# A change to a kernel

A Trainium2 kernel in Tile for eight cores. Each change is traced through the code before it is run; then its result is given, and at the end why.

## The inputs

From the reference program:

~~~python
D_MODEL = 1024
BATCH = 1
SEQ = 1024
DEPTH = 2
HEAD_DIM = 64
M_HEADS = 4
M_DIM = 64
CONV_WIDTH = 4
CHUNK = 128
S_HEADS = 8
S_KV_HEADS = 2
WINDOW = 128
D_HEADS = 4
D_QK = 32
D_V = 64
Q_BLOCK = 128
ROPE_THETA = 10000.0
D_FF = 4 * D_MODEL
EPS = 1e-6
M_WIDTH = M_HEADS * M_DIM
S_WIDTH = S_HEADS * HEAD_DIM
S_KV_WIDTH = S_KV_HEADS * HEAD_DIM
D_QK_WIDTH = D_HEADS * 2 * D_QK
D_WIDTH = D_HEADS * D_V
MIX_WIDTH = M_WIDTH + S_WIDTH + D_WIDTH
SPLIT_SIZES = (M_WIDTH, M_WIDTH, M_WIDTH, M_WIDTH, M_HEADS, M_HEADS,
               S_WIDTH, S_KV_WIDTH, S_KV_WIDTH,
               D_QK_WIDTH, D_QK_WIDTH, D_WIDTH)
IN_WIDTH = sum(SPLIT_SIZES)
kernel_name = 'hybrid_mlstm_swa_diffattn_block'
_drawn_inputs = setup_float32
def setup_float32(seed: int = 0) -> dict:
    key = jax.random.key(0)
    ks = jax.random.split(key, 21)
    f32 = jnp.float32
    def nrm(k, shape, scale):
        return jax.random.normal(k, shape, f32) * scale
    def gain(k, shape):
        return 1.0 + 0.02 * jax.random.normal(k, shape, f32)
    return {
        'x': jax.random.normal(ks[0], (BATCH, SEQ, D_MODEL), f32),
        'w_in': nrm(ks[1], (DEPTH, D_MODEL, IN_WIDTH), D_MODEL ** -0.5),
        'conv_w': nrm(ks[2], (DEPTH, CONV_WIDTH, 2 * M_WIDTH), CONV_WIDTH ** -0.5),
        'conv_b': nrm(ks[3], (DEPTH, 2 * M_WIDTH), 0.01),
        'i_bias': nrm(ks[4], (DEPTH, M_HEADS), 0.1),
        'f_bias': 3.0 + nrm(ks[5], (DEPTH, M_HEADS), 0.5),
        'm_norm_g': gain(ks[6], (DEPTH, M_WIDTH)),
        'sinks': nrm(ks[7], (DEPTH, S_HEADS), 0.5),
        'lam_q1': nrm(ks[8], (DEPTH, D_QK), 0.1),
        'lam_k1': nrm(ks[9], (DEPTH, D_QK), 0.1),
        'lam_q2': nrm(ks[10], (DEPTH, D_QK), 0.1),
        'lam_k2': nrm(ks[11], (DEPTH, D_QK), 0.1),
        'sub_g': gain(ks[12], (DEPTH, D_V)),
        'w_out': nrm(ks[13], (DEPTH, MIX_WIDTH, D_MODEL), MIX_WIDTH ** -0.5),
        'w_up': nrm(ks[14], (DEPTH, D_MODEL, D_FF), D_MODEL ** -0.5),
        'w_down': nrm(ks[15], (DEPTH, D_FF, D_MODEL), D_FF ** -0.5),
        'g_pre_mix': gain(ks[16], (DEPTH, D_MODEL)),
        'g_post_mix': gain(ks[17], (DEPTH, D_MODEL)),
        'g_pre_mlp': gain(ks[18], (DEPTH, D_MODEL)),
        'g_post_mlp': gain(ks[19], (DEPTH, D_MODEL)),
    }
def setup_float32(seed=0):
    import zlib
    import numpy as np
    out = dict(_drawn_inputs(seed))
    spreads = {}
    factors = {'conv_b': 8.0,
     'i_bias': 64.0,
     'm_norm_g': 15.801,
     'sinks': 34.022,
     'sub_g': 13.056,
     'g_post_mix': 2.798,
     'g_pre_mlp': 3.265,
     'g_post_mlp': 3.481}
    for name, (base, spread) in spreads.items():
        noise = np.random.default_rng([zlib.crc32(name.encode()), seed]).standard_normal(out[name].shape)
        drawn = base * np.exp(spread * noise) if base else spread * noise
        out[name] = __import__('jax').numpy.asarray(drawn.astype(out[name].dtype))
    for name, factor in factors.items():
        out[name] = (out[name] * factor).astype(out[name].dtype)
    return out
def setup_inputs():
    return {k: jnp.asarray(v).astype(jnp.bfloat16) for k, v in setup_float32(0).items()}
~~~

## The kernel

This version passes the check below. Parts that the changes do not touch are left out, as marked.

~~~python
import math
from contextlib import ExitStack
import numpy as np
import ml_dtypes
import concourse.bass as bass
import concourse.tile as tile
from concourse import mybir
from concourse.replica_groups import get_cc_xor_peer_info
F32 = mybir.dt.float32
BF = mybir.dt.bfloat16
ACT = mybir.ActivationFunctionType
OP = mybir.AluOpType
AX = mybir.AxisListType
# ... lines 14 to 20 left out
def _tables():
# ... lines 22 to 24 left out
    for d, sc in ((64, 64**-0.5), (64, 1.0), (32, 32**-0.5), (32, 1.0)):
# ... lines 26 to 49 left out
    ctab = np.zeros((8, 4, 24), np.float32)
# ... lines 51 to 67 left out
def kernel(tc, ins, outs):
    nc = tc.nc
    PE, V, S, G = nc.tensor, nc.vector, nc.scalar, nc.gpsimd
    tabs = {k: nc.inline_tensor(v, name=k) for k, v in _tables().items()}
    pid = nc.partition_id()
    with ExitStack() as es:
        cp = es.enter_context(tc.sbuf_pool(name="const", bufs=1))
        wp = es.enter_context(tc.sbuf_pool(name="wts", bufs=10))
        sp = es.enter_context(tc.sbuf_pool(name="work", bufs=1))
# ... lines 77 to 79 left out
        def ps(shape, dt=F32, name="s"):
            return pp.tile(shape, dt, tag="s", name=name, bufs=6)
        def acc(shape, name="acc"):
            return pp.tile(shape, F32, tag="acc", name=name, bufs=2)
# ... lines 84 to 93 left out
        S.dma_start(out=vrow[0:16, :], in_=ins["g_pre_mix"].rearrange("l (a b) -> (l a) b", b=128))
        S.dma_start(out=vrow[16:32, :], in_=ins["g_pre_mlp"].rearrange("l (a b) -> (l a) b", b=128))
        S.dma_start(out=vrow[32:64, :], in_=ins["conv_w"].rearrange("l j (a b) -> (l j a) b", b=128))
        flight = []
        gate = []
        def after(d, what):
            tc.add_manual_dep(d.ins, what.ins.name, mybir.DependencyInfo(mybir.DependencyClass.Sync, mybir.DependencyReason.DATA), reason="load order")
# ... lines 101 to 130 left out
        ctab = load(nc.sync, "ctab", [4, 24], F32, tabs["t_ctab"][bass.ds(pid * 4, 4), :])
# ... lines 132 to 137 left out
        dqp = core2[:, 256:768].rearrange("p (m d) -> p m d", d=64)
        tri, mlt, shb = masks[:, 0:128], masks[:, 128:256], masks[0:64, 256:512]
# ... lines 140 to 143 left out
        G.dma_start(out=gb[:, 0:2], in_=ins["i_bias"].rearrange("l h -> h l"), allow_slow_non_contiguous=True)
        G.dma_start(out=gb[:, 2:4], in_=ins["f_bias"].rearrange("l h -> h l"), allow_slow_non_contiguous=True)
        blk = load(G, "blk", [4, 512], F32, tabs["t_blk"][:, :])
        def bload(q, name, n):
            return load(q, name + "_r", [128, DEPTH * n], BF, ins[name].rearrange("(o l) n -> o (l n)", o=1).to_broadcast([128, DEPTH * n]))
        sinks = bload(G, "sinks", 8)
        lamv = [bload(G, n, 32) for n in ("lam_q1", "lam_k1", "lam_q2", "lam_k2")]
        wffn = {0: [], 1: []}
        def fill():
            for l in range(DEPTH):
                for key in ("A", "B", "E", "C", "D", "O0", "O1"):
# ... lines 155 to 160 left out
        filler = fill()
        ones4 = cp.tile([4, 128], F32, name="ones4")
        V.memset(ones4[:], 1.0)
# ... lines 164 to 169 left out
        one1 = cp.tile([128, 1], F32, name="one1")
        V.memset(one1[:], 1.0)
        hT = cp.tile([128, 8, 136], BF, name="hT")
        gath = cp.tile([128, 8, PW], BF, name="gath")
        gath2 = cp.tile([64, 8, 134], F32, name="gath2")
# ... lines 175 to 178 left out
        G.tensor_copy(x[:], xb[:])
# ... lines 180 to 185 left out
        prevslot = (pid + 7) % 8
        def allgather(dst, src):
            with tc.collective(replica_groups=GROUPS, shared_outs=[dst], sems=1) as cc:
                (recv,) = cc.sems
                inc = cc.remote_dma_broadcast_einops(dst, src, remote_sem=recv, repeat="R p f -> S p R f")
                cc.wait_inc(recv, inc, acquire=[dst])
        vcol = cp.tile([128, 64], F32, name="vcol")
        vcolb = cp.tile([128, 32], BF, name="vcolb")
        gbf = cp.tile([4, 4], F32, name="gbf")
        nsink = cp.tile([128, 16], F32, name="nsink")
        lam = cp.tile([128, 2], F32, name="lam")
        def raw_T(xa):
            out = []
            for hf in range(2):
                p = ps([128, 4, 128], BF, name="xT")
                for k in range(4):
                    PE.transpose(p[:, k, :], xa[:, (4 * hf + k) * 128:(4 * hf + k + 1) * 128], idb[:])
# ... lines 203 to 211 stand in the diff
            S.activation(junk[:], xa, ACT.Square, scale=1.0 / 32.0, accum_out=ss[:])
            S.activation(ss[:], ss[:], ACT.Ln, bias=epst[0:P, :])
            return ss
        def expo(src, e, name, P=128):
            r = s2.tile([P, 1], F32, name=name, padded_shape=[128, 1])
            S.activation(r[:], src[:], ACT.Exp, scale=e)
            return r
        def sig_tail(e):
            V.tensor_scalar(e, e, 1e18, None, OP.min)
            S.activation(e, e, ACT.Ln, bias=one1[:])
            S.activation(e, e, ACT.Exp, scale=-1.0)
        def rope_op(d0, d1, src, n, half, c0):
            cs = rope[:, c0:c0 + half].unsqueeze(1).to_broadcast([128, 2 * n, half])
            sn = rope[:, c0 + half:c0 + 2 * half].unsqueeze(1).to_broadcast([128, 2 * n, half])
            t1 = s2.tile([128, n, 2, half], BF, name="rt1", padded_shape=[128, 8, 2, 32])
            t2 = s2.tile([128, n, 2, half], BF, name="rt2", padded_shape=[128, 8, 2, 32])
            s3 = src.rearrange("p (n f) -> p n f", f=half)
            V.tensor_tensor(t1[:].rearrange("p n w f -> p (n w) f"), s3, cs, OP.mult)
            V.tensor_tensor(t2[:].rearrange("p n w f -> p (n w) f"), s3, sn, OP.mult)
            V.tensor_tensor(d0, t1[:, :, 0, :], t2[:, :, 1, :], OP.subtract)
            return V.tensor_tensor(d1, t1[:, :, 1, :], t2[:, :, 0, :], OP.add)
        def warm(n):
            p = ps([128, 512], name="warm")
            for _ in range(n):
# ... lines 236 to 238 left out
        b3 = blk[:].rearrange("p (h t) -> p h t", h=4)
        for l in range(DEPTH):
            W = wmix[l]
            xa = xbf
            warm(9 if l else 2)
            pt = raw_T(xa)
            if l == 0:
                pv = ps([128, 64], BF, name="pv")
# ... lines 247 to 250 left out
            gcol = vcol[:, l * 8:l * 8 + 8]
            gt_ = gain_T(pt, gcol, hT[:, :, 8:136])
# ... lines 253 to 257 left out
            def proj(w, rhs, out):
                for k in range(8):
                    PE.matmul(out, hT[:, k, 8:136], rhs(w, k), start=k == 0, stop=k == 7)
            pay = sp.tile([128, PW], BF, name="pay")
            pA = ps([128, 512])
            proj(W["A"], lambda w, k: w[:, k, :], pA[:])
            zA = sp.tile([128, 256], BF, name="zA")
            S.activation(zA[:], pA[:, 0:256], ACT.Identity, scale=r[:])
            V.memset(pay[:, PV0:PSK].rearrange("p (h d) -> p h d", d=65)[:, :, 64:65], 1.0)
            S.activation(pay[:, PV0:PSK].rearrange("p (h d) -> p h d", d=65)[:, :, 0:64], pA[:, 256:512].rearrange("p (h d) -> p h d", d=64), ACT.Identity, scale=r[:])
            rope_op(dkp[:, :, 0:16], dkp[:, :, 16:32], zA[:], 8, 16, 160)
            prb = ps([128, 128], name="prb")
# ... lines 270 to 273 left out
            if l:
                hpay = sp.tile([128, 8, 3], BF, name="hpay")
                V.tensor_tensor(hpay[:], hT[:, :, 133:136], rb[:, 128:131].unsqueeze(1).to_broadcast([128, 8, 3]), OP.mult)
                allgather(hgath[:], hpay[:].rearrange("p k t -> p (k t)"))
            pB = ps([128, 512])
            proj(W["B"], lambda w, k: w[:, k, :], pB[:])
            zB = sp.tile([128, 128], BF, name="zB")
            S.activation(zB[:], pB[:, 0:128], ACT.Identity, scale=r[:])
            skr = sp.tile([128, 2, 64], BF, name="skr")
            rope_op(skr[:, :, 0:32], skr[:, :, 32:64], zB[:], 2, 32, 64)
# ... lines 284 to 289 stand in the diff
                xsh = sp.tile([3, 1024], BF, name="xsh")
                rh = expo(lnh, -0.5, "rh", 3)
                V.tensor_scalar(xsh[:], xhb[:], rh[:], ctab[0:3, 16:17], OP.mult, OP.mult)
            ptk = ps([128, 5, 128], BF, name="ptk")
            for a in range(4):
                PE.transpose(ptk[:, a, :], dkp[:, 2 * a:2 * a + 2, :].rearrange("p m d -> p (m d)"), idb[:])
            PE.transpose(ptk[:, 4, :], skr[:].rearrange("p h d -> p (h d)"), idb[:])
            S.copy(pay[:, 0:512].rearrange("p (a b) -> p a b", a=4), ptk[:, 0:4, :])
            pk = V.tensor_copy(pay[:, PSK:PSV], ptk[:, 4, :])
            if l:
                with tc.issue_after(pk.ins):
                    pk = V.tensor_scalar(hT[:, :, 5:8], hgath[:, bass.ds(prevslot, 1), :].rearrange("p o (k t) -> p (o k) t", t=3), flag[:], None, OP.mult)
            ownk = sp.tile([128, 512], BF, name="ownk")
            S.activation(ownk[:], ptk[:, 0:4, :].rearrange("p a b -> p (a b)"), ACT.Identity, scale=keep)
            kk = sp.tile([128, 2, 128], BF, name="kk")
            V.tensor_copy(kk[:, 1, :], ptk[:, 4, :])
            allgather(gath[:], pay[:])
            seen = sp.tile([1, 1], BF, name="seen")
            gate.append(G.tensor_copy(seen[:], gath[0:1, 0, 0:1]))
            if l == 0:
                sug = bload(nc.sync, "sub_g", 64)
# ... lines 311 to 319 stand in the diff
                    PE.matmul(pg[:, g, :], W["E"][:, k, 4 * g:4 * g + 4], hT[:, k, 8:136], start=k == 0, stop=k == 7)
            if l == 0:
                with tc.issue_after(dv0.ins):
                    V.tensor_copy(gbf[:], gb[:])
            gz = sp.tile([4, 2, 128], F32, name="gz")
            with tc.issue_after(pk.ins):
                V.tensor_tensor(gz[:], pg[:], rb[0:4, 3:131].unsqueeze(1).to_broadcast([4, 2, 128]), OP.mult)
            iz = sp.tile([4, 128], F32, name="iz")
            V.tensor_scalar(iz[:], gz[:, 0, :], gbf[:, l:l + 1], None, OP.add)
            fz = sp.tile([4, 128], F32, name="fz")
            fzi = V.tensor_scalar(fz[:], gz[:, 1, :], gbf[:, 2 + l:3 + l], None, OP.add)
            fa = sp.tile([4, 128], F32, name="fa")
            S.activation(fa[:], fz[:], ACT.Abs)
            S.activation(fa[:], fa[:], ACT.Exp, scale=-1.0)
            S.activation(fa[:], fa[:], ACT.Ln, bias=one1[0:4, :])
            pE = ps([128, 512], name="pE")
            proj(W["E"], lambda w, k: w[:, k, 8:520].rearrange("p (g i d) -> p i g d", g=2, i=4), pE[:])
            zE = sp.tile([128, 512], BF, name="zE")
            S.activation(zE[:], pE[:], ACT.Identity, scale=r[:])
            if l == 0:
                pth = ps([128, 8, 4], BF, name="pth")
                for k in range(8):
                    PE.transpose(pth[:, k, 0:3], xsh[:, k * 128:(k + 1) * 128], idb[0:3, 0:3])
                V.tensor_tensor(hT[:, :, 5:8], pth[:, :, 0:3], gcol.unsqueeze(2).to_broadcast([128, 8, 3]), OP.mult)
# ... lines 344 to 346 left out
            with tc.issue_after(cui.ins) if l else ExitStack():
              (G if l else V).tensor_tensor(diag[:], idb[:].unsqueeze(1).to_broadcast([128, 16, 128]), vcolb[:, 16 * l:16 * l + 16].unsqueeze(2).to_broadcast([128, 16, 128]), OP.mult)
            for half in range(2):
                pC = ps([128, 2, 256], name="pC")
                for i in range(2):
                    for k in range(8):
                        PE.matmul(pC[:, i, 0:131], W["C"][:, k, (2 * half + i) * 128:(2 * half + i + 1) * 128], hT[:, k, 5:136], start=k == 0, stop=k == 7)
                with tc.issue_after(fzi.ins):
                  zcv = V.tensor_tensor(zc[:, 2 * half:2 * half + 2, 0:131], pC[:, :, 0:131], rb[:].unsqueeze(1).to_broadcast([128, 2, 131]), OP.mult)
            sqp = sp.tile([128, 8, 64], BF, name="sqp")
            with tc.issue_after(zcv.ins):
                rsq = rope_op(sqp[:, :, 0:32], sqp[:, :, 32:64], zE[:], 8, 32, 0)
            lf = sp.tile([4, 128], F32, name="lf")
            with tc.issue_after(rsq.ins):
                V.scalar_tensor_tensor(lf[:], fz[:], 0.0, fa[:], OP.min, OP.subtract)
            bb = sp.tile([4, 128], F32, name="bb")
            V.tensor_tensor_scan(bb[:], ones4[:], lf[:], 0.0, OP.mult, OP.add)
            aa = sp.tile([4, 128], F32, name="aa")
            V.tensor_tensor(aa[:], iz[:], bb[:], OP.subtract)
            Mp = sp.tile([4, 128], BF, name="Mp")
            V.tensor_tensor_scan(Mp[:], ones4[:], aa[:], -3e38, OP.mult, OP.max)
            nb = sp.tile([4, 128], F32, name="nb")
            S.mul(nb[:], bb[:], -1.0)
            bdM = sp.tile([4, 4, 128], BF, name="bdM", tag="n2")
            V.scalar_tensor_tensor(bdM[:], b3, -1.0, Mp[:].unsqueeze(1).to_broadcast([4, 4, 128]), OP.mult, OP.mult)
            pc = ps([128, 4, 128], name="pc")
            for a in range(4):
# ... lines 374 to 382 stand in the diff
            pts = ps([128, 4, 128], BF, name="pts")
            for i in range(4):
                PE.transpose(pts[:, i, :], sqp[:, 2 * i:2 * i + 2, :].rearrange("p g d -> p (g d)"), idb[:])
            S.copy(qz1[0:64, 0], ptd[0:64])
            S.copy(qz1[64:128, 1], ptd[64:128])
            q3 = V.tensor_copy(qzs[0:64, 0], pts[0:64])
            V.tensor_copy(qzs[64:128, 1], pts[64:128])
            ec = sp.tile([128, 4, 128], F32, name="ec", tag="m2")
            S.activation(ec[:], pc[:], ACT.Exp, scale=-1.0)
            clamp = V.tensor_scalar(ec[:], ec[:], 1e18, None, OP.min)
            S.activation(ec[:], ec[:], ACT.Ln, bias=one1[:])
            S.activation(ec[:], ec[:], ACT.Exp, scale=-1.0)
            prev = sp.tile([128, 128], BF, name="prev")
            with tc.issue_after(clamp.ins):
                V.tensor_copy(kk[:, 0, :], gath[:, bass.ds(prevslot, 1), PSK:PSV].rearrange("p o f -> p (o f)"))
                nsx = V.tensor_copy(prev[:], gath[:, bass.ds(prevslot, 1), PSV:PW].rearrange("p o f -> p (o f)"))
            if l == 0:
                with tc.issue_after(rsq.ins):
# ... lines 401 to 404 left out
            def sw_s(u):
                g = u // 2
                p = ps([128, 2, 256], name="swS")
                for w in range(2):
                    PE.matmul(p[:, w, :], qzs[:, g, 2 * (u % 2) + w, :], kk[:].rearrange("p b k -> p (b k)"), start=w == 0, stop=False)
                PE.matmul(p[:], idb[:], swam.unsqueeze(1).to_broadcast([128, 2, 256]), start=False, stop=True)
                h = slice(2 * u, 2 * u + 2)
                V.tensor_reduce(smx[:, h], p[:], AX.X, OP.max)
                V.scalar_tensor_tensor(smx[:, h], smx[:, h], -1.0, nsink[:, l * 8 + 2 * u:l * 8 + 2 * u + 2], OP.mult, OP.min)
                Pp = s2.tile([128, 2, 256], BF, name="Pp")
                for w in range(2):
                    S.activation(Pp[:, w, :], p[:, w, :], ACT.Exp, bias=smx[:, 2 * u + w:2 * u + w + 1], accum_out=sden[:, 2 * u + w:2 * u + w + 1])
                swP[u] = Pp
            def sw_t(u):
                p = ps([128, 4, 128], BF, name="swT")
                for w in range(2):
                    for b in range(2):
                        PE.transpose(p[:, 2 * w + b, :], swP[u][:, w, b * 128:(b + 1) * 128], idb[:])
                PT = sp.tile([128, 4, 128], BF, name="PTs", bufs=4)
                (S.copy if u % 2 else V.tensor_copy)(PT[:], p[:])
                swT[u] = PT
            def sw_pv(u):
                g = u // 2
                for w in range(2):
                    h = 2 * u + w
                    PE.matmul(pSo[:, h, :], swT[u][:, 2 * w, :], prev[:, g * 64:64 + g * 64], start=True, stop=False)
                    PE.matmul(pSo[:, h, :], swT[u][:, 2 * w + 1, :], pay[:, PSV + g * 64:PSV + 64 + g * 64], start=False, stop=True)
# ... lines 432 to 434 left out
            def p1(a, u):
                kc = slice(a * 128, (a + 1) * 128)
                b, hf = u // 2, u % 2
                q = qz1[:, b, a, :]
                p = ps([128, 512], name="p1")
                if hf == 0:
                    PE.matmul(p[:], q, gath[:, 0:4, kc], start=True, stop=True)
                else:
                    PE.matmul(p[:, 0:384], q, gath[:, 4:7, kc], start=True, stop=True)
                    PE.matmul(p[:, 384:512], q, ownk[:, kc], start=True, stop=False)
                    PE.matmul(p[:, 384:512], idb[:], tri, start=False, stop=True)
                red = V.tensor_reduce(dmx[:, a, b, hf:hf + 1], p[:], AX.X, OP.max, negate=True)
                if u == 3:
                    V.tensor_tensor(dqp[:, 2 * a:2 * a + 2, 32:33], dmx[:, a, :, 0:1], dmx[:, a, :, 1:2], OP.min)
                return red
            def q2(a):
                p = ps([128, 128], BF, name="q2")
                PE.transpose(p[:], dqp[:, 2 * a:2 * a + 2, :].rearrange("p m d -> p (m d)"), idb[:])
                cp_ = V.tensor_copy if a == 3 else S.copy
                cp_(qz2[0:64, 0, a, :], p[0:64, :])
                cp_(qz2[64:128, 1, a, :], p[64:128, :])
            def p2(a, u):
                kc = slice(a * 128, (a + 1) * 128)
                p = ps([128, 2, 2, 128], name="p2")
                for jj in range(2):
                    j = 2 * u + jj
                    if j < 7:
                        PE.matmul(p[:, jj], gath[:, j, kc], qz2[:, :, a, :], start=True, stop=True)
                    else:
# ... lines 464 to 471 stand in the diff
                    for j in range(8):
                        src = gath[:, j, PV0 + a * 65:PV0 + (a + 1) * 65] if j < 7 else pay[:, PV0 + a * 65:PV0 + (a + 1) * 65]
                        PE.matmul(po[:, b, :], dPT[a, j // 2][:, j % 2, b, :], src, start=j == 0, stop=j == 7)
                rd = s2.tile([128, 2], F32, name="rd")
                V.reciprocal(rd[:], po[:, :, 64])
                o1 = s2.tile([128, 64], F32, name="o1")
                V.tensor_scalar(o1[:], po[:, 1, 0:64], rd[:, 1:2], lam[:, l:l + 1], OP.mult, OP.mult)
                V.scalar_tensor_tensor(oo[:, a, :], po[:, 0, 0:64], rd[:, 0:1], o1[:], OP.mult, OP.add)
                hj = s2.tile([128, 64], BF, name="hj")
                hs = s2.tile([128, 1], F32, name="hsd")
                S.activation(hj[:], oo[:, a, :], ACT.Square, scale=0.125, accum_out=hs[:])
                S.activation(hs[:], hs[:], ACT.Ln, bias=epst[:])
                S.activation(hs[:], hs[:], ACT.Exp, scale=-0.5)
                V.scalar_tensor_tensor(mix[:, 768 + a * 64:832 + a * 64], oo[:, a, :], hs[:], sug[:, 64 * l:64 * l + 64], OP.mult, OP.mult)
            mT = sp.tile([128, 8, 128], BF, name="mT", tag="m2")
            def mix_T(ks, eng):
                p = ps([128, 4, 128], BF, name="mTp")
                for i, k in enumerate(ks):
                    PE.transpose(p[:, i, :], mix[:, k * 128:(k + 1) * 128], idb[:])
                eng(mT[:, ks[0]:ks[-1] + 1, :], p[:, 0:len(ks), :])
            def outp(ks, hf, first=False, last=False):
                for k in ks:
                    PE.matmul(py[hf][:], mT[:, k, :], W["O0" if k < 4 else "O1"][:, k % 4, hf * 512:(hf + 1) * 512], start=first and k == ks[0], stop=last and k == ks[-1])
            if l == 0:
                pW = acc([128, 512], name="pW")
                PE.matmul(pW[:], onesb[:], bdM[:].rearrange("p h t -> p (h t)"), start=True, stop=False)
                PE.matmul(pW[:], idb[:], mlt.unsqueeze(1).to_broadcast([128, 4, 128]), start=False, stop=True)
                paT = ps([128, 4], name="paT")
# ... lines 500 to 502 left out
                Wt = sp.tile([128, 4, 128], F32, name="Wt")
                for h in range(4):
                    S.activation(Wt[:, h, :], pW[:, h * 128:(h + 1) * 128], ACT.Exp, bias=aT[:, h:h + 1])
            p1(0, 0); r01 = p1(0, 1)
            mqk = sp.tile([128, 4, 128], BF, name="mqk")
            with tc.issue_after(r01.ins):
                V.tensor_tensor(mqk[:, 2:4, :], pc[:, 2:4, :], ec[:, 2:4, :], OP.mult)
            V.scalar_tensor_tensor(mqk[:, 0:2, :], pc[:, 0:2, :], 0.125, ec[:, 0:2, :], OP.mult, OP.mult)
            sw_s(0); p1(0, 2); p1(0, 3); sw_s(1)
            if l:
                pW = acc([128, 512], name="pW")
                PE.matmul(pW[:], onesb[:], bdM[:].rearrange("p h t -> p (h t)"), start=True, stop=False)
                PE.matmul(pW[:], idb[:], mlt.unsqueeze(1).to_broadcast([128, 4, 128]), start=False, stop=True)
                paT = ps([128, 4], name="paT")
# ... lines 517 to 519 left out
                Wt = sp.tile([128, 4, 128], F32, name="Wt")
                for h in range(4):
                    S.activation(Wt[:, h, :], pW[:, h * 128:(h + 1) * 128], ACT.Exp, bias=aT[:, h:h + 1])
            mix = sp.tile([128, 1024], BF, name="mix", tag="n2")
            if l:
                pD = acc([128, 256], name="pD")
                proj(W["D"], lambda w, k: w[:, k, 0:256], pD[:])
                v1 = sp.tile([128, 4, 65], BF, name="v1")
                V.memset(v1[:, :, 64:65], 1.0)
                S.activation(v1[:, :, 0:64], pD[:].rearrange("p (h d) -> p h d", h=4), ACT.Identity, scale=r[:])
            if l:
                ptr = ps([128, 2, 128], BF, name="ptr")
                for i in range(2):
                    PE.transpose(ptr[:, i, :], mqk[:, 2 + i, :], idb[:])
                kr = sp.tile([128, 2, 128], BF, name="kr")
                S.copy(kr[:], ptr[:])
            p1(1, 0); r11 = p1(1, 1); q2(0)
            if l == 0:
              with tc.issue_after(r11.ins):
                for q in range(DEPTH):
                    ex = []
                    for k2 in range(2):
# ... lines 542 to 544 left out
                        V.tensor_reduce(su[:], pr[:], AX.X, OP.add)
                        e = s2.tile([128, 1], F32, name=f"lex{k2}")
                        S.activation(e[:], su[:], ACT.Exp)
                        ex.append(e)
                    li = 0.8 - 0.6 * math.exp(-0.3 * q)
                    V.scalar_tensor_tensor(lam[:, q:q + 1], ex[1][:], -li, ex[0][:], OP.add, OP.subtract)
                    V.tensor_scalar(sug[:, 64 * q:64 * q + 64], sug[:, 64 * q:64 * q + 64], 1.0 - li, None, OP.mult)
            if l == 0:
                pD = acc([128, 256], name="pD")
                proj(W["D"], lambda w, k: w[:, k, 0:256], pD[:])
                v1 = sp.tile([128, 4, 65], BF, name="v1")
                V.memset(v1[:, :, 64:65], 1.0)
                S.activation(v1[:, :, 0:64], pD[:].rearrange("p (h d) -> p h d", h=4), ACT.Identity, scale=r[:])
            if l == 0:
                ptr = ps([128, 2, 128], BF, name="ptr")
                for i in range(2):
# ... lines 561 to 637 stand in the diff
            V.tensor_copy(wb[:], pw[:])
            cu = sp.tile([64, 32, 65], BF, name="cu", tag="f4")
# ... lines 640 to 681 stand in the diff
                    PE.matmul(pI[:, i, :], mqk[64 * par:64 * par + 64, i, :], cst[64 * par:64 * par + 64, i, :], start=True, stop=True)
                V.tensor_tensor(num[:, par::2, :], pI[:], sc3[:, 1, par::2].unsqueeze(2).to_broadcast([128, 2, 65]), OP.mult)
# ... lines 684 to 695 stand in the diff
            S.activation(hs4[:], hs4[:], ACT.Exp, scale=-0.5)
# ... lines 697 to 711 stand in the diff
                for hf in range(2):
# ... lines 713 to 724 stand in the diff
                    V.tensor_tensor(rr[:], rr[:], cc[0][:], OP.mult)
                for hf in range(2):
                    o = slice(hf * 512, (hf + 1) * 512)
                    V.scalar_tensor_tensor(xbf[:, o], pgv[:, o], rr[:], xin[:, o], OP.mult, OP.add)
                def update(behind):
                    with tc.issue_after(behind.ins):
                        V.scalar_tensor_tensor(x[:], pgv[:], rr[:], xin[:], OP.mult, OP.add)
                return update
            xup = post(py, gpm[:, l * 1024:(l + 1) * 1024], x, None)
            warm(9)
            pt = raw_T(xbf)
            h2T = sp.tile([128, 8, 128], BF, name="h2T", tag="u2")
            xup(gain_T(pt, vcol[:, 16 + l * 8:24 + l * 8], h2T[:]))
            lnm = ln_ms(xbf[:], 128)
            cc = (expo(lnm, -1.0, "c1"), expo(lnm, -2.0, "c2"))
            us = {}
            def up(i):
                wu = wffn[l][i][0]
                pu = ps([128, 4, 128], name="pu")
# ... lines 744 to 750 left out
            def down(i):
                wd = wffn[l][i][1]
                for hf in range(2):
                    for f in range(4):
                        PE.matmul(py[hf][:], us[i][:, f, :], wd[:, f, hf * 512:(hf + 1) * 512], start=i == 0 and f == 0, stop=i == 7 and f == 3)
            while len(wffn[l]) < 8:
                next(filler)
            if l + 1 < DEPTH:
                while "D" not in wmix[l + 1]:
                    next(filler)
            py = [acc([128, 512], name="py") for _ in range(2)]
# ... lines 762 to 766 left out
            xup = post(py, gpf[:, l * 1024:(l + 1) * 1024], x, cc)
        out = outs[0][0]
        with tc.collective(replica_groups=GROUPS, shared_outs=[gath[:]], sems=2) as cc:
            lanes = {}
            for arm in tc.SwitchCoreId([mybir.EngineType.Pool]):
                rank, chip = arm.logical % 8, arm.logical - arm.logical % 8
                if rank == 0:
                    cc.wait_entry_barrier(synchronizes=[gath[:]])
                for hf in range(2):
                    o = slice(hf * 512, (hf + 1) * 512)
                    if rank:
                        to = get_cc_xor_peer_info(arm.logical, rank, node_id_4=arm.node_id_4)
                        cc.remote_dma(gath[:, rank, o], xbf[:, o], remote_sem=cc.sems[hf], pid=to.peer_pid, routing_id=to.peer_routing_id, dma_engine_mask=to.peer_dma_mask)
                    else:
                        n = sum(get_cc_xor_peer_info(chip + q, q, node_id_4=arm.node_id_4).peer_dma_mask.bit_count() for q in range(1, 8))
                        cc.wait_inc(cc.sems[hf], n, acquire=[gath[:, :, o]])
        nc.sync.dma_start(out=out[0:128, :], in_=xbf[:])
        for hf in range(2):
            o = slice(hf * 512, (hf + 1) * 512)
            nc.sync.dma_start(out=out[128:1024, o].rearrange("(r p) f -> p r f", p=128), in_=gath[:, 1:8, o])
~~~

## The check

Each version is built for the chip and then run in the instruction-level simulator with its race detector on. The run must end, and the outputs must be finite and agree with the reference within bounds. A version can fail by a data race, a semaphore race, a deadlock, NaN or inf, wrong values, a read of memory that it has not written, or a refusal by the build. The simulator fills memory that was never written with NaN and refuses most reads of bytes that still belong to an earlier tile. Tile gives a tile its slot at its first write; tiles of one tag take their slots in the order in which the code first writes them, while other ready work may be reordered; a deadlock over slots is found when the kernel is built. The race detector takes semaphore waits and drains, with what follows from them, as order. Queue order serves between TensorE's matmuls and transposes, except in the row-tile case below; on another engine it does not order a compute instruction's write after an earlier compute instruction's read, whatever the distance. It also counts as data races, when nothing orders them, two engines on one PSUM bank and 32-partition quadrant, reads included; two matmuls from different row tiles of one tiling mode into one bank and quadrant; and two Pool instructions in which different Q7 cores both read or both write the same 16 partitions, the cores being counted from each operand's start partition. A wait on an engine's compute instruction covers its earlier compute instructions. Most reads of SBUF or PSUM bytes last written under another tensor's name are refused, padding included.

## Change 1, to the kernel above

~~~diff
--- before.py
+++ after.py
@@ -203,9 +203,12 @@
                 out.append(p)
             return out
         def gain_T(pt, gcol, dst):
-            for k in range(4):
-                S.activation(dst[:, k], pt[0][:, k], ACT.Identity, scale=gcol[:, k:k + 1])
-            return V.tensor_tensor(dst[:, 4:8], pt[1][:], gcol[:, 4:8].unsqueeze(2).to_broadcast([128, 4, 128]), OP.mult)
+            for hf in range(2):
+                b = 4 * hf
+                for k in range(2):
+                    S.activation(dst[:, b + k], pt[hf][:, k], ACT.Identity, scale=gcol[:, b + k:b + k + 1])
+                last = V.tensor_tensor(dst[:, b + 2:b + 4], pt[hf][:, 2:4], gcol[:, b + 2:b + 4].unsqueeze(2).to_broadcast([128, 2, 128]), OP.mult)
+            return last
         def ln_ms(xa, P):
             junk = sp.tile([P, 1024], BF, name="junk", padded_shape=[128, 1024])
             ss = s2.tile([P, 1], F32, name="ss", padded_shape=[128, 1])
@@ -284,6 +287,9 @@
             S.activation(pay[:, PSV:PW], pB[:, 128:256], ACT.Identity, scale=r[:])
             zdq = sp.tile([128, 256], BF, name="zdq")
             zq_ = S.activation(zdq[:], pB[:, 256:512], ACT.Identity, scale=r[:])
+            if l:
+                rope_op(dqp[:, :, 0:16], dqp[:, :, 16:32], zdq[:], 8, 16, 128)
+                V.memset(dqp[:, :, 32:33], 0.0)
             if l == 0:
                 with tc.issue_after(zq_.ins):
                     lnh = ln_ms(xhb[:], 3)
@@ -311,9 +317,6 @@
                 mng = bload(nc.sync, "m_norm_g", 256)
             while "O1" not in W:
                 next(filler)
-            if l == 0:
-                gpm = bload(nc.sync, "g_post_mix", 1024)
-                gpf = bload(nc.sync, "g_post_mlp", 1024)
             pg = ps([4, 2, 128], name="pg")
             for g in range(2):
                 for k in range(8):
@@ -374,9 +377,8 @@
                 for j in range(4):
                     PE.matmul(pc[:, a, :], diag[:, j * 4 + a, :], zc[:, a, j:j + 128], start=j == 0, stop=False)
                 PE.matmul(pc[:, a, :], cbr[0:1, l * 512 + a * 128:l * 512 + (a + 1) * 128], onesb[0:1, :], start=False, stop=True)
-            rope_op(dqp[:, :, 0:16], dqp[:, :, 16:32], zdq[:], 8, 16, 128)
-            if l:
-                V.memset(dqp[:, :, 32:33], 0.0)
+            if l == 0:
+                rope_op(dqp[:, :, 0:16], dqp[:, :, 16:32], zdq[:], 8, 16, 128)
             ptd = ps([128, 4, 128], BF, name="ptd")
             for a in range(4):
                 PE.transpose(ptd[:, a, :], dqp[:, 2 * a:2 * a + 2, :].rearrange("p m d -> p (m d)"), idb[:])
@@ -464,8 +466,8 @@
                         PE.matmul(p[:, jj], ownk[:, kc], qz2[:, :, a, :], start=True, stop=False)
                         PE.matmul(p[:, jj], idb[:], mlt.unsqueeze(1).to_broadcast([128, 2, 128]), start=False, stop=True)
                 PT = sp.tile([128, 2, 2, 128], BF, name="PTd", bufs=6)
-                S.activation(PT[:], p[:], ACT.Exp)
                 dPT[a, u] = PT
+                return S.activation(PT[:], p[:], ACT.Exp)
             def pvd(a):
                 po = acc([128, 2, 65], name="pDo")
                 for b in range(2):
@@ -561,77 +563,55 @@
                     PE.transpose(ptr[:, i, :], mqk[:, 2 + i, :], idb[:])
                 kr = sp.tile([128, 2, 128], BF, name="kr")
                 S.copy(kr[:], ptr[:])
-            sw_t(0); p1(1, 2); p1(1, 3); sw_t(1)
-            if l:
-                vw = sp.tile([128, 4, 65], BF, name="vw")
-                G.tensor_tensor(vw[:], v1[:], Wt[:, :, 127:128].to_broadcast([128, 4, 65]), OP.mult)
-                pU = ps([64, 4, 65], name="pU")
-                for h in range(4):
-                    PE.matmul(pU[:, h, :], kr[:, h // 2, (h % 2) * 64:(h % 2) * 64 + 64], vw[:, h, :], start=True, stop=True)
-                pay2 = sp.tile([64, 134], F32, name="pay2")
-                V.memset(pay2[:, 130:134], 0.0)
-                S.copy(pay2[:].bitcast(BF)[:, 0:260], pU[:].rearrange("p h c -> p (h c)"))
-                V.tensor_copy(pay2[0:4, 130:131], bb[:, 127:128])
-                V.tensor_copy(pay2[0:4, 131:132], Mp[:, 127:128])
-                allgather(gath2[:], pay2[:])
-            if l == 0:
-                vw = sp.tile([128, 4, 65], BF, name="vw")
-                G.tensor_tensor(vw[:], v1[:], Wt[:, :, 127:128].to_broadcast([128, 4, 65]), OP.mult)
-                pU = ps([64, 4, 65], name="pU")
-                for h in range(4):
-                    PE.matmul(pU[:, h, :], kr[:, h // 2, (h % 2) * 64:(h % 2) * 64 + 64], vw[:, h, :], start=True, stop=True)
-                pay2 = sp.tile([64, 134], F32, name="pay2")
-                V.memset(pay2[:, 130:134], 0.0)
-                S.copy(pay2[:].bitcast(BF)[:, 0:260], pU[:].rearrange("p h c -> p (h c)"))
-                V.tensor_copy(pay2[0:4, 130:131], bb[:, 127:128])
-                V.tensor_copy(pay2[0:4, 131:132], Mp[:, 127:128])
-                allgather(gath2[:], pay2[:])
+            sw_t(0); p1(1, 2); p1(1, 3); sw_t(1); p2(0, 0); sw_s(2); p2(0, 1); p1(2, 0)
+            vw = sp.tile([128, 4, 65], BF, name="vw")
+            G.tensor_tensor(vw[:], v1[:], Wt[:, :, 127:128].to_broadcast([128, 4, 65]), OP.mult)
+            pU = ps([64, 4, 65], name="pU")
+            for h in range(4):
+                PE.matmul(pU[:, h, :], kr[:, h // 2, (h % 2) * 64:(h % 2) * 64 + 64], vw[:, h, :], start=True, stop=True)
+            pay2 = sp.tile([64, 134], F32, name="pay2")
+            V.memset(pay2[:, 130:134], 0.0)
+            S.copy(pay2[:].bitcast(BF)[:, 0:260], pU[:].rearrange("p h c -> p (h c)"))
+            V.tensor_copy(pay2[0:4, 130:131], bb[:, 127:128])
+            V.tensor_copy(pay2[0:4, 131:132], Mp[:, 127:128])
+            allgather(gath2[:], pay2[:])
             gate.append(G.tensor_copy(seen[:], gath2[0:1, 0, 0:1]))
-            p2(0, 0); p2(0, 1); sw_s(2); p2(0, 2)
-            p1(2, 0); q2(1); p2(0, 3); p1(2, 1); sw_s(3); p2(1, 0); p1(2, 2); p2(1, 1); r23 = p1(2, 3)
-            pvd(0); sw_t(2); p2(1, 2); r30 = p1(3, 0); q2(2)
+            if l == 0:
+                for _ in range(2):
+                    next(filler)
+                gpm = bload(nc.sync, "g_post_mix", 1024)
+                gpf = bload(nc.sync, "g_post_mlp", 1024)
+            p2(0, 2); q2(1); p2(0, 3); p1(2, 1); sw_s(3); p2(1, 0); p1(2, 2); p2(1, 1); p1(2, 3)
             bl = gath2[0:4, :, 130]
             Ml = gath2[0:4, :, 131]
             Bx = sp.tile([4, 9], F32, name="Bx")
-            V.memset(Bx[:, 0:1], 0.0)
-            with tc.issue_after((r23 if l else r30).ins):
-              V.tensor_tensor_scan(Bx[:, 1:9], ones4[:, 0:8], bl, 0.0, OP.mult, OP.add)
+            Bs = sp.tile([4, 2, 9], F32, name="Bs")
+            G.memset(Bs[:, 0, 0:1], 0.0)
+            G.tensor_copy(Bs[:, 0, 1:9], bl)
+            for d, src, dst in ((1, Bs[:, 0], Bs[:, 1]), (2, Bs[:, 1], Bs[:, 0]), (4, Bs[:, 0], Bx[:])):
+                G.tensor_copy(dst[:, 0:d], src[:, 0:d])
+                G.tensor_tensor(dst[:, d:9], src[:, d:9], src[:, 0:9 - d], OP.add)
             lw = sp.tile([4, 8], F32, name="lw")
-            V.tensor_tensor(lw[:], Ml, Bx[:, 0:8], OP.subtract)
-            V.tensor_tensor(lw[:], lw[:], ctab[:, 0:8], OP.min)
+            G.tensor_tensor(lw[:], Ml, Bx[:, 0:8], OP.subtract)
+            G.tensor_tensor(lw[:], lw[:], ctab[:, 0:8], OP.min)
             mu = sp.tile([4, 4], F32, name="mu")
-            V.tensor_reduce(mu[:, 0:1], lw[:], AX.X, OP.max)
-            V.tensor_scalar(mu[:, 1:2], mu[:, 0:1], 0.0, -1.0, OP.max, OP.mult)
+            hm = sp.tile([4, 6], F32, name="hm")
+            G.tensor_tensor(hm[:, 0:4], lw[:, 0:4], lw[:, 4:8], OP.max)
+            G.tensor_tensor(hm[:, 4:6], hm[:, 0:2], hm[:, 2:4], OP.max)
+            G.tensor_tensor(mu[:, 0:1], hm[:, 4:5], hm[:, 5:6], OP.max)
+            G.tensor_scalar(mu[:, 1:2], mu[:, 0:1], 0.0, -1.0, OP.max, OP.mult)
             ww = sp.tile([4, 8], F32, name="ww")
             S.activation(ww[:], lw[:], ACT.Exp, bias=mu[:, 1:2])
-            V.tensor_tensor(mu[:, 3:4], Bx[:, bass.ds(pid, 1)], mu[:, 1:2], OP.subtract)
+            G.tensor_tensor(mu[:, 3:4], Bx[:, bass.ds(pid, 1)], mu[:, 1:2], OP.subtract)
             bdw = sp.tile([4, 8, 4], F32, name="bdw")
-            V.tensor_tensor(bdw[:], b3[:, :, 0:8].rearrange("p h j -> p j h"), ww[:].unsqueeze(2).to_broadcast([4, 8, 4]), OP.mult)
+            G.tensor_tensor(bdw[:], b3[:, :, 0:8].rearrange("p h j -> p j h"), ww[:].unsqueeze(2).to_broadcast([4, 8, 4]), OP.mult)
             st = sp.tile([4, 3, 128], F32, name="st")
             Mt = sp.tile([4, 128], F32, name="Mt")
             G.tensor_scalar(Mt[:], Mp[:], mu[:, 3:4], None, OP.max)
             G.tensor_tensor(st[:, 0, :], Mp[:], Mt[:], OP.subtract)
             G.tensor_tensor(st[:, 2, :], nb[:], Mt[:], OP.subtract)
-            S.activation(st[:, 1, :], Mt[:], ACT.Exp, scale=-1.0, bias=mu[:, 3:4])
-            S.activation(st[:, 0:3:2, :], st[:, 0:3:2, :], ACT.Exp)
+            pvd(0); sw_t(2); p2(1, 2); p1(3, 0); q2(2)
             p2(1, 3); p1(3, 1)
-            pO = acc([128, 256], name="pO")
-            proj(W["D"], lambda w, k: w[:, k, 256:512], pO[:])
-            nr = sp.tile([128, 1], F32, name="nr")
-            V.tensor_scalar(nr[:], r[:], -1.0, None, OP.mult)
-            sgo = sp.tile([128, 256], F32, name="sgo")
-            S.activation(sgo[:], pO[:], ACT.Exp, scale=nr[:])
-            sw_t(3); p2(2, 0); p1(3, 2); p2(2, 1); r33 = p1(3, 3)
-            with tc.issue_after(r33.ins):
-                V.tensor_scalar(sgo[:], sgo[:], 1e18, None, OP.min)
-            S.activation(sgo[:], sgo[:], ACT.Ln, bias=one1[:])
-            S.activation(sgo[:], sgo[:], ACT.Exp, scale=-1.0)
-            G.tensor_tensor(sgo[:], sgo[:], mng[:, 256 * l:256 * l + 256], OP.mult)
-            pvd(1); p2(2, 2); p2(2, 3)
-            pSo = acc([128, 8, 64], name="pSo")
-            for u in range(4):
-                sw_pv(u)
-            q2(3)
             pw = ps([64, 32], name="pw")
             PE.matmul(pw[:], ones4[:, 0:64], bdw[:].rearrange("p j h -> p (j h)"), start=True, stop=True)
             wb = sp.tile([64, 32], F32, name="wb")
@@ -640,42 +620,57 @@
             cu4 = cu[:].rearrange("p (j h) c -> p j h c", h=4)
             U4 = gath2[:].rearrange("p j c -> p (j c)").bitcast(BF).rearrange("p (j c) -> p j c", j=8)[:, :, 0:260].rearrange("p j (h c) -> p j h c", h=4)
             wb4 = wb[:].rearrange("p (j h) -> p j h", h=4).unsqueeze(3)
-            V.tensor_tensor(cu4[:, 4:7], U4[:, 4:7], wb4[:, 4:7].to_broadcast([64, 3, 4, 65]), OP.mult)
-            cui = G.tensor_tensor(cu4[:, 0:4], U4[:, 0:4], wb4[:, 0:4].to_broadcast([64, 4, 4, 65]), OP.mult)
-            pvd(2)
+            cui = G.tensor_tensor(cu4[:, 0:7], U4[:, 0:7], wb4[:, 0:7].to_broadcast([64, 7, 4, 65]), OP.mult)
+            S.activation(st[:, 1, :], Mt[:], ACT.Exp, scale=-1.0, bias=mu[:, 3:4])
+            S.activation(st[:, 0:3:2, :], st[:, 0:3:2, :], ACT.Exp)
+            pO = acc([128, 256], name="pO")
+            proj(W["D"], lambda w, k: w[:, k, 256:512], pO[:])
+            nr = sp.tile([128, 1], F32, name="nr")
+            V.tensor_scalar(nr[:], r[:], -1.0, None, OP.mult)
+            sgo = sp.tile([128, 256], F32, name="sgo")
+            S.activation(sgo[:], pO[:], ACT.Exp, scale=nr[:])
+            sw_t(3); p2(2, 0); p1(3, 2); p2(2, 1); p1(3, 3)
+            pvd(1); p2(2, 2); e23 = p2(2, 3)
+            pSo = acc([128, 8, 64], name="pSo")
+            for u in range(4):
+                sw_pv(u)
+            q2(3)
+            with tc.issue_after(cui.ins):
+                G.tensor_scalar(sgo[:], sgo[:], 1e18, None, OP.min)
+            pcs = ps([128, 2, 65], name="pcs")
+            for j in range(7):
+                for w in range(2):
+                    PE.matmul(pcs[:], shb[:, 128 * w:128 * w + 128], cu[:, 4 * j + w:4 * j + 4:2, :], start=j == 0 and w == 0, stop=j == 6 and w == 1)
+            cst = sp.tile([128, 2, 65], BF, name="cst")
+            V.tensor_copy(cst[:], pcs[:])
             sc = sp.tile([128, 4, 128], BF, name="sc")
             for par in range(2):
                 pS = ps([128, 2, 128], name="pSm")
                 for i in range(2):
                     PE.matmul(pS[:, i, :], mqk[64 * par:64 * par + 64, 2 + i, :], mqk[64 * par:64 * par + 64, i, :], start=True, stop=True)
                 V.tensor_tensor(sc[:, par::2, :], pS[:], Wt[:, par::2, :], OP.mult)
-            p2(3, 0); p2(3, 1); p2(3, 2); p2(3, 3)
             pst = ps([128, 3, 4], name="pst")
             for i in range(3):
                 PE.transpose(pst[:, i, :], st[:, i, :], idf[0:4, 0:4])
             sc3 = sp.tile([128, 3, 4], F32, name="sc3")
             V.tensor_copy(sc3[:], pst[:])
-            pN = ps([128, 4, 65], name="pN")
-            for h in range(4):
-                PE.matmul(pN[:, h, :], sc[:, h, :], v1[:, h, :], start=True, stop=True)
-            numl = sp.tile([128, 4, 65], F32, name="numl")
-            S.copy(numl[:], pN[:])
-            pcs = ps([128, 2, 65], name="pcs")
-            for j in range(7):
-                for w in range(2):
-                    PE.matmul(pcs[:], shb[:, 128 * w:128 * w + 128], cu[:, 4 * j + w:4 * j + 4:2, :], start=j == 0 and w == 0, stop=j == 6 and w == 1)
-            cst = sp.tile([128, 2, 65], BF, name="cst")
-            V.tensor_copy(cst[:], pcs[:])
+            p2(3, 0); p2(3, 1); pvd(2); p2(3, 2); e33 = p2(3, 3)
+            with tc.issue_after(e33.ins):
+                S.activation(sgo[:], sgo[:], ACT.Ln, bias=one1[:])
+            S.activation(sgo[:], sgo[:], ACT.Exp, scale=-1.0)
+            G.tensor_tensor(sgo[:], sgo[:], mng[:, 256 * l:256 * l + 256], OP.mult)
             es_ = sp.tile([128, 8], F32, name="es_")
             V.tensor_tensor(es_[:], sinks[:, l * 8:l * 8 + 8], smx[:], OP.add)
             S.activation(es_[:], es_[:], ACT.Exp)
             V.tensor_tensor(sden[:], sden[:], es_[:], OP.add)
             V.reciprocal(sden[:], sden[:])
             V.tensor_tensor(mix[:, 256:768].rearrange("p (h d) -> p h d", h=8), pSo[:], sden[:].unsqueeze(2).to_broadcast([128, 8, 64]), OP.mult)
-            pvd(3)
-            mix_T((2, 3, 4, 5), S.copy)
+            pN = ps([128, 4, 65], name="pN")
+            for h in range(4):
+                PE.matmul(pN[:, h, :], sc[:, h, :], v1[:, h, :], start=True, stop=True)
+            numl = sp.tile([128, 4, 65], F32, name="numl")
+            V.tensor_tensor(numl[:], pN[:], sc3[:, 0, :].unsqueeze(2).to_broadcast([128, 4, 65]), OP.mult)
             num = sp.tile([128, 4, 65], F32, name="num")
-            G.tensor_tensor(numl[:], numl[:], sc3[:, 0, :].unsqueeze(2).to_broadcast([128, 4, 65]), OP.mult)
             for par in range(2):
                 pI = ps([128, 2, 65], name="pI")
                 for i in range(2):
@@ -684,12 +679,12 @@
             V.tensor_tensor(num[:], num[:], numl[:], OP.add)
             nq = sp.tile([128, 4, 64], F32, name="nq")
             V.tensor_tensor(nq[:], num[:, :, 0:64], num[:, :, 0:64], OP.mult)
+            hs4 = sp.tile([128, 4], F32, name="hs4")
+            V.tensor_reduce(hs4[:], nq[:], AX.X, OP.add)
             dn = sp.tile([128, 4], F32, name="dn")
             V.scalar_tensor_tensor(dn[:], num[:, :, 64], -1.0, num[:, :, 64], OP.mult, OP.max)
             V.tensor_tensor(dn[:], dn[:], sc3[:, 2, :], OP.max)
             V.reciprocal(dn[:], dn[:])
-            hs4 = sp.tile([128, 4], F32, name="hs4")
-            V.tensor_reduce(hs4[:], nq[:], AX.X, OP.add)
             V.tensor_tensor(hs4[:], hs4[:], dn[:], OP.mult)
             V.tensor_tensor(hs4[:], hs4[:], dn[:], OP.mult)
             S.activation(hs4[:], hs4[:], ACT.Ln, scale=1.0 / 64.0, bias=epst[:])
@@ -697,15 +692,17 @@
             V.tensor_tensor(hs4[:], hs4[:], dn[:], OP.mult)
             V.tensor_tensor(nq[:], num[:, :, 0:64], hs4[:].unsqueeze(2).to_broadcast([128, 4, 64]), OP.mult)
             V.tensor_tensor(mix[:, 0:256], nq[:].rearrange("p h d -> p (h d)"), sgo[:], OP.mult)
+            pvd(3)
+            mix_T((2, 3, 4, 5), S.copy)
             py = [ps([128, 512], name="py") for _ in range(2)]
             outp((2, 3, 4, 5), 0, first=True)
             outp((2, 3, 4, 5), 1, first=True)
+            mix_T((0, 1), V.tensor_copy)
+            for hf in range(2):
+                outp((0, 1), hf)
             mix_T((6, 7), S.copy)
             for hf in range(2):
-                outp((6, 7), hf)
-            mix_T((0, 1), V.tensor_copy)
-            for hf in range(2):
-                outp((0, 1), hf, last=True)
+                outp((6, 7), hf, last=True)
             def post(py, gt, xin, cc):
                 sa = s2.tile([128, 2], F32, name="psa")
                 pgv = sp.tile([128, 1024], F32, name="pgv", tag="f4", padded_shape=[128, 1040])
@@ -713,12 +710,14 @@
                     o = slice(hf * 512, (hf + 1) * 512)
                     junk = sp.tile([128, 512], BF, name="junk", padded_shape=[128, 1024])
                     S.activation(junk[:], py[hf][:], ACT.Square, scale=1.0 / 32.0, accum_out=sa[:, hf:hf + 1])
-                    V.tensor_tensor(pgv[:, o], py[hf][:], gt[:, o], OP.mult)
+                V.tensor_tensor(pgv[:, 0:512], py[0][:], gt[:, 0:512], OP.mult)
                 ss = s2.tile([128, 1], F32, name="pss")
                 if cc is None:
-                    V.tensor_tensor(ss[:], sa[:, 0:1], sa[:, 1:2], OP.add)
+                    sm = V.tensor_tensor(ss[:], sa[:, 0:1], sa[:, 1:2], OP.add)
                 else:
-                    V.scalar_tensor_tensor(ss[:], sa[:, 0:1], sa[:, 1:2], cc[1][:], OP.add, OP.mult)
+                    sm = V.scalar_tensor_tensor(ss[:], sa[:, 0:1], sa[:, 1:2], cc[1][:], OP.add, OP.mult)
+                with tc.issue_after(sm.ins):
+                    V.tensor_tensor(pgv[:, 512:1024], py[1][:], gt[:, 512:1024], OP.mult)
                 S.activation(ss[:], ss[:], ACT.Ln, bias=epst[:])
                 rr = expo(ss, -0.5, "pr")
                 if cc is not None:
~~~

### Trace

1. Hunks in order.
 - gain_T: each half of `dst` is now split between ScalarE (2 slices) and VectorE (2 slices), so both engines read `pt[0]` and `pt[1]`.
 - Layer 1: rope into `dqp` and the memset of column 32 move up behind `zdq`. Layer 0 keeps the old place.
 - `gpm`/`gpf` loads move behind the second gate, after two `next(filler)`.
 - `p2` returns its Exp instruction.
 - The vw/pU/pay2/allgather block is merged for both layers and moved behind `p2(0,0); sw_s(2); p2(0,1); p1(2,0)`.
 - The scan over `bl`, and `lw`, `mu`, `bdw`, move from VectorE to Pool; new tiles `Bs`, `hm`.
 - `cu4` is written by Pool alone; the `sgo` clamp moves to Pool.
 - `pcs`, `sc`, `pst`, `pN`, `pvd(2)`, `pvd(3)` and the sgo tail are reordered; `numl` is formed on VectorE from PSUM.
 - `outp` order becomes (2..5), (0,1), (6,7); `post` delays the second half of `pgv`.

2. gain_T. `pt[hf]` is [128,4,128] bf16, 1024 bytes in one bank, and ScalarE slices 0:2 meet VectorE slices 2:4. Is this a bank conflict? Both operands are one Tile tensor, and Tile serializes any two engines on one bank of a tensor. The indices are hf=0: 0,1 and 2:4; hf=1: 4,5 and 6:8, with gcol matching. All eight slices are written once. The returned `last` is a VectorE instruction, as before, so `xup(...)` still anchors its VectorE update on its own engine.

3. Early rope in layer 1. Does it overwrite `dqp` still needed? The last layer-0 reader is the transpose in `q2(3)`, traced earlier in program order, so Tile's write-after-read dependency covers it. `zdq` is written just above by `zq_`. Column 32 is zeroed before `ptd` transposes, and `p1(a,3)` writes it later. In layer 0 the rope stays before `ptd`. No column loses its writer.

4. Filler and gains. Lines 155-160 are left out. The weight order is the generator's own and does not change; only two steps come earlier. There are seven layer-0 mix tiles in ten slots. If a step loads two tiles, the eleventh waits for a slot such as A's, whose only printed reader is `proj(W["A"]...)`, long past. The gates it could name are already appended. `gpm` first feeds `post`, well after. No cycle can be drawn from printed lines.

5. PTd slots, bufs=6. Before `pvd(0)`: (0,0),(0,1),(0,2),(0,3),(1,0),(1,1), exactly six. Then `pvd(0)` frees four, and (1,2),(1,3),(2,0),(2,1) bring the live count to six. `pvd(1)` frees four; (2,2),(2,3),(3,0),(3,1) make six again. `pvd(2)` precedes (3,2) and (3,3). Every seventh tile has its releasing matmuls earlier in PE order, so there is no deadlock.

6. Order of producers: `q2(0)` before p2(0,0); p1(1,3) before `q2(1)`; p1(2,3) before `q2(2)`, which precedes p2(2,0); p1(3,3) before `q2(3)`, which precedes p2(3,0). `Pp` order is sw_s 0,1, sw_t 0,1, sw_s 2,3, sw_t 2,3, the old order.

7. acc tag, two slots, before the FFN's `py`: pW, pD, po0, pO, po1, pSo, po2, po3. For po2 the slot of po1 is freed by pvd(1)'s readers. po3 needs one more, and the `pSo` multiply into `mix[:, 256:768]` stands before `pvd(3)`. For po1 the slot of po0 is free, and for pSo that of pO, read by the sgo Exp. All releases precede.

8. Pool scan. `Bs[:,0]` = [0,b0..b7]. d=1: Bs1[0]=0, Bs1[i]=Bs0[i]+Bs0[i-1] for 1..8. d=2: Bs0[0:2] copied, Bs0[2:9]=Bs1[2:9]+Bs1[0:7]. d=4: Bx[0:4] copied, Bx[4:9]=Bs0[4:9]+Bs0[0:5]. Bx[3]=b0+b1+b2; Bx[8]=b0+...+b7, element 0 of the window being zero. All nine bytes groups are written before `lw` reads Bx[0:8]. Source and destination differ in each add, so no operand overlaps itself.

9. Max tree: 8 to 4 in hm[0:4], to 2 in hm[4:6], to mu[0]. `mu[:,1]` = -max(mu0,0), as before. mu[:,2] is never read. `Bx[:, bass.ds(pid, 1)]` on Pool: pid is the value VectorE and SP indexing already use; whether it is snapped for Pool is not printed, and no printed line contradicts it.

10. Pool legality. gath2, Bs, lw, bdw, cu, sgo are all SBUF; the Trainium skill's PSUM page forbids PSUM to GpSimd, and no new Pool operand lies there (`wb` is the SBUF copy of pw). Do different Q7 cores touch the same partitions? Every operand starts at partition 0, so core k keeps partitions 16k..16k+15 throughout. WAR on reused Bs halves is inside core 0, and Tile tracks it as well.

11. `cu4[:, 0:7]`: j=0..6, and pcs reads 4*j+w up to row 27, so row group 7 stays unread. Tag f4 still goes cu, then pgv; pcs reads cu before pgv is written.

12. st and sc3: rows 0 and 2 by Pool, row 1 by ScalarE, in-place Exp over 0:3:2, then the pst transposes, then `sc3`. `numl` = pN * sc3 row 0 has one PSUM input and is legal; num adds it. The algebra equals the old copy-then-multiply.

13. sgo: Exp, Pool clamp, Ln behind e33, Exp, Pool multiply by mng, then `mix[:, 0:256]`. Is `issue_after(cui.ins)` circular? cui depends on wb and gath2, neither on sgo. e33 depends on q2(3) and pvd(2), neither on the clamp or the Ln of sgo. For e33 both ends are ScalarE; for cui both are Pool.

14. outp: start on k=2, none on 0,1, stop on k=7. Groups py[0], py[1] occupy separate banks. All of mix is written before its transpose: 256:768, 0:256, then 768:1024 after pvd(3). In post, pgv[:,512:1024] follows `sm` and precedes both xbf halves.

15. gath2 between layers: its readers, now Pool only, feed layer 0's result, and the layer-1 gath exchange that peers must receive depends on that. The next gath2 broadcast cannot outrun them.

16. Weighing: no wrong index, missing writer, slot cycle or illegal operand was found. The riskiest new access is the shared reading of `pt[hf]` by ScalarE and VectorE, closed by Tile's same-bank serialization; next is the runtime-indexed Bx read on Pool. Added space is 72 and 24 data bytes, and the total cannot be formed. The forecast is that the version passes.

Verdict before the run: it passes the check (chance of passing: 82 in 100).

### Result

The version was refused by the build.

~~~text
AssertionError: tensor_tensor on nc.gpsimd: min with in0 dt.float32, in1 dt.float32 and out dt.float32 has no Pool-engine datapath: with a floating-point out the Pool engine runs only pow, or add, subtract and mult on floating-point inputs (neuron-cc: NCC_IBIR766 "the Pool engine only supports pow/add/subtract/mult for float TensorTensor", or NCC_IXCG966 / NCC_IXCG083 when in0 is a 32- or 64-bit integer); use nc.vector.tensor_tensor
~~~

## Trying a fix

The message refuses a tensor_tensor on nc.gpsimd with op min, both inputs and the output float32; with a floating-point output Pool accepts only pow, add, subtract and mult there. The only such min is `G.tensor_tensor(lw[:], lw[:], ctab[:, 0:8], OP.min)`: `lw` and `ctab` are F32. Change 1 set it off by turning the V of that line into G. Its three `hm` lines, which halve 8 values to 4, 2 and 1 with OP.max on F32 tiles, carry the same slip and would be refused next. Step 10 checked memory and cores, not the operator. A repair has to supply the min and the maximum on an engine that has them. VectorE has both, and one tensor_reduce replaces the tree; the additions, subtractions, products and scalar forms can stay on Pool.

~~~diff
--- before.py
+++ after.py
@@ -594,10 +594,7 @@
             lw = sp.tile([4, 8], F32, name="lw")
             G.tensor_tensor(lw[:], Ml, Bx[:, 0:8], OP.subtract)
-            G.tensor_tensor(lw[:], lw[:], ctab[:, 0:8], OP.min)
+            V.tensor_tensor(lw[:], lw[:], ctab[:, 0:8], OP.min)
             mu = sp.tile([4, 4], F32, name="mu")
-            hm = sp.tile([4, 6], F32, name="hm")
-            G.tensor_tensor(hm[:, 0:4], lw[:, 0:4], lw[:, 4:8], OP.max)
-            G.tensor_tensor(hm[:, 4:6], hm[:, 0:2], hm[:, 2:4], OP.max)
-            G.tensor_tensor(mu[:, 0:1], hm[:, 4:5], hm[:, 5:6], OP.max)
+            V.tensor_reduce(mu[:, 0:1], lw[:], AX.X, OP.max)
             G.tensor_scalar(mu[:, 1:2], mu[:, 0:1], 0.0, -1.0, OP.max, OP.mult)
             ww = sp.tile([4, 8], F32, name="ww")
~~~

No floating-point tensor_tensor with min or max remains on Pool in the printed lines. The Pool max and min that stay are tensor_scalar forms, and the passing kernel already runs such a max for `Mt`. Tile orders the two hand-overs between Pool and VectorE, and neither feeds back into `pay2`, so no cycle arises. Dropping `hm` frees 24 data bytes. What remains open is a fault that the refusal hid: the runtime index of `Bx` on Pool, the earlier fillers, or total space. Chance of passing: 77 in 100.

The patched version passed the check.

The run confirms that the build accepts the patched version and that the whole check passes; it was not run on a chip. The patch cures the fault for the check. It gives up the Pool placement of the `min` and of the max tree, and adds two hand-overs between Pool and VectorE. The `hm` lines were never built without the `min`, so their refusal rests on the rule. The printed code shows no further place to mend.

## Why change 1 failed

The deciding rule comes from the message: what Pool runs between two tensors depends on the operator and the dtypes. The earlier Pool adds into `Bs` and `Bx` and the subtract into `lw` are within its list. Before the change the `min` and the `tensor_reduce` for the maximum stood on VectorE, and that engine choice protected them.

On a chip. The build refuses this version, so no program exists and nothing reaches a chip.

The trace in hindsight. Step 10, "Pool legality", is the step that failed. It checked memory space (SBUF, not PSUM) and the Q7 core map, and stopped there, without asking which operators Pool runs. Steps 8 and 9 verified the arithmetic of the scan and of the max tree without that question either. The printed code gave a hint: Pool's two-tensor operations in the printed kernel before the change use only `OP.mult` and `OP.subtract`, while its one `OP.max` is a `tensor_scalar`, and in the printed lines this diff is the first to hand Pool a two-tensor `min` or `max`. The list itself comes from the message.

No step traced the `min` of `lw` against `ctab` at all, and step 16, which found no illegal operand and ranked other accesses as the riskiest, carried that gap into a wrong forecast. Step 9's remark that `pid` indexing on Pool was unproven is answered by the patched version, which keeps that line and passes. Its "8 to 4" tree was correct as arithmetic, but by the message's list could not be built.

To carry over. When a change moves `tensor_tensor` work from VectorE to Pool, check each operation against what Pool runs for its dtypes, not just its memory and partitions: float32 add, subtract and mult build there, float32 `min` is refused, and by the message's list `max` would be too.
